# A change to a kernel

A Trainium2 kernel in Tile for eight cores. Each change is traced through the code before it is run; then its result is given, and at the end why.

## The inputs

From the reference program:

~~~python
D_MODEL = 1024
BATCH = 1
SEQ = 512
DEPTH = 1
CHUNK = 64
RET_HEADS = 8
RET_QK_DIM = 64
RET_V_DIM = 128
DSA_HEADS = 8
DSA_HEAD_DIM = 64
DSA_KV_LATENT = 128
IDX_HEADS = 8
IDX_DIM = 64
IDX_TOPK = 256
Q_BLOCK = 128
N_BUCKETS = 32
MAX_DISTANCE = 128
N_GROUPS = 4
EXPERTS_PER_GROUP = 4
N_EXPERTS = N_GROUPS * EXPERTS_PER_GROUP
EXPERT_FF = 256
EXPERT_TOPK = 2
MOE_BLOCK = 4096
ROPE_BASE = 10000.0
NORM_EPS = 1e-6
GN_EPS = 1e-5
IN_SPLITS = (RET_HEADS * RET_QK_DIM, RET_HEADS * RET_QK_DIM, RET_HEADS * RET_V_DIM, RET_HEADS * RET_V_DIM,
             DSA_HEADS * DSA_HEAD_DIM, DSA_KV_LATENT, IDX_HEADS * IDX_DIM, IDX_DIM, IDX_HEADS)
D_IN = sum(IN_SPLITS)
kernel_name = "chunk_causal_retention_dsa_hmoe_block"
_drawn_inputs = setup_float32
def setup_float32(seed: int = 0) -> dict:
    key = jax.random.key(0)
    ks = jax.random.split(key, 24)
    f = jnp.float32
    L, D = DEPTH, D_MODEL
    RV = RET_HEADS * RET_V_DIM
    DV = DSA_HEADS * DSA_HEAD_DIM
    def nrm(k, shape, scale):
        return jax.random.normal(k, shape, f) * scale
    def gain(k, shape):
        return 1.0 + 0.05 * jax.random.normal(k, shape, f)
    return {
        "x": nrm(ks[0], (BATCH, SEQ, D), 1.0),
        "c": nrm(ks[1], (BATCH, D), 1.0),
        "w_ada": nrm(ks[2], (L, D, 6 * D), 0.5 * D ** -0.5),
        "b_ada": nrm(ks[3], (L, 6 * D), 0.01),
        "norm_mix_g": gain(ks[4], (L, D)),
        "w_in": nrm(ks[5], (L, D, D_IN), D ** -0.5),
        "ret_gn_g": gain(ks[6], (L, RV)),
        "dsa_kv_norm_g": gain(ks[7], (L, DSA_KV_LATENT)),
        "w_dsa_kv_up": nrm(ks[8], (L, DSA_KV_LATENT, 2 * DSA_HEAD_DIM), DSA_KV_LATENT ** -0.5),
        "rel_bias": nrm(ks[9], (N_BUCKETS, DSA_HEADS), 0.5),
        "w_ret_out": nrm(ks[10], (L, RV, D), RV ** -0.5),
        "w_dsa_out": nrm(ks[11], (L, DV, D), DV ** -0.5),
        "w_gate": nrm(ks[12], (L, D, 2 * D), D ** -0.5),
        "b_gate": nrm(ks[13], (L, 2 * D), 0.01),
        "w_o": nrm(ks[14], (L, D, D), D ** -0.5),
        "norm_ffn_g": gain(ks[15], (L, D)),
        "w_group_router": nrm(ks[16], (L, D, N_GROUPS), D ** -0.5),
        "b_group_router": nrm(ks[17], (L, N_GROUPS), 0.01),
        "w_expert_router": nrm(ks[18], (L, D, N_EXPERTS), D ** -0.5),
        "b_expert_router": nrm(ks[19], (L, N_EXPERTS), 0.01),
        "w_exp_gate": nrm(ks[20], (L, N_EXPERTS, D, EXPERT_FF), D ** -0.5),
        "w_exp_up": nrm(ks[21], (L, N_EXPERTS, D, EXPERT_FF), D ** -0.5),
        "w_exp_down": nrm(ks[22], (L, N_EXPERTS, EXPERT_FF, D), EXPERT_FF ** -0.5),
        "norm_final_g": gain(ks[23], (D,)),
    }
def setup_float32(seed=0):
    import zlib
    import numpy as np
    out = dict(_drawn_inputs(seed))
    spreads = {}
    factors = {'b_ada': 4.94,
     'norm_mix_g': 3.725,
     'ret_gn_g': 8.0,
     'dsa_kv_norm_g': 8.0,
     'rel_bias': 4.734,
     'b_gate': 8.0,
     'norm_ffn_g': 3.402,
     'b_group_router': 8.0,
     'b_expert_router': 35.953}
    for name, (base, spread) in spreads.items():
        noise = np.random.default_rng([zlib.crc32(name.encode()), seed]).standard_normal(out[name].shape)
        drawn = base * np.exp(spread * noise) if base else spread * noise
        out[name] = __import__('jax').numpy.asarray(drawn.astype(out[name].dtype))
    for name, factor in factors.items():
        out[name] = (out[name] * factor).astype(out[name].dtype)
    return out
def setup_inputs():
    return {k: jnp.asarray(v).astype(jnp.bfloat16) for k, v in setup_float32(0).items()}
~~~

## The kernel

This version passes the check below. Parts that the changes do not touch are left out, as marked.

~~~python
import math
import ml_dtypes
import numpy as np
import concourse.bass as bass
from concourse import mybir
AF = mybir.ActivationFunctionType
ALU = mybir.AluOpType
AX = mybir.AxisListType
BF = mybir.dt.bfloat16
F16 = mybir.dt.float16
F32 = mybir.dt.float32
I16 = mybir.dt.int16
# ... lines 13 to 15 left out
NBIAS = 584
# ... lines 17 to 35 left out
def _tables():
# ... lines 37 to 39 left out
    E = np.zeros((128, 4, 128))
# ... lines 41 to 43 left out
    for par in range(2):
# ... lines 45 to 56 left out
    for par in range(2):
# ... lines 58 to 63 left out
    rs = np.zeros((128, 4, 64))
    for d in range(64):
        rs[d, 0, d] = 1
        rs[64 + d, 2, d] = 1
        s = d + 32 if d < 32 else d - 32
        sg = -1.0 if d < 32 else 1.0
        rs[s, 1, d] = sg
# ... lines 71 to 92 left out
    order = ["ones", "hm", "hq", "iota", "adm", "Em", "neg0", "perm", "rs", "cen", "cos", "sin"]
    for k in order:
# ... lines 95 to 97 left out
        parts.append(a)
    blob = np.concatenate(parts, 1).astype(np.float16)
    idb = np.eye(128).astype(ml_dtypes.bfloat16)
    dec = np.zeros((8, 128, 512))
    jl = np.arange(128)[:, None]
    il = np.arange(512)[None, :]
    for h in range(8):
        g = 1.0 - 2.0 ** (-5.0 - h)
        dec[h] = np.exp(np.log(g) * np.abs(il - jl)) * (il // 64 >= jl // 64) / 8.0
    hot = np.zeros((8, 32, NBIAS))
    m = np.arange(NBIAS)
    for c in range(8):
        hot[c, _rel_bucket(m - 455 - 8 * c), m] = 1
    gsel = np.zeros((8, 16, 256))
    for c in range(8):
        for e in range(2):
            gsel[c, 2 * c + e, e * 128 : (e + 1) * 128] = 1
# ... lines 115 to 121 stand in the diff
def kernel(tc, ins, outs):
    nc = tc.nc
    V, S, G, T, SP = nc.vector, nc.scalar, nc.gpsimd, nc.tensor, nc.sync
    blob_np, cols, ef_np, idb_np, dec_np, hot_np, gsel_np, coef_np = _tables()
    blob_d = nc.inline_tensor(blob_np, name="blob_tbl")
    ef_d = nc.inline_tensor(ef_np, name="ef_tbl")
# ... lines 128 to 130 left out
    gsel_d = nc.inline_tensor(gsel_np, name="gsel_tbl")
    coef_d = nc.inline_tensor(coef_np, name="coef_tbl")
    scr = nc.dram_tensor("bias_scr", [8, NBIAS], BF)
    x, out = ins["x"], outs[0]
    x2 = x.rearrange("b s d -> (b s) d")
    out2 = out.rearrange("b s d -> (b s) d")
    wada = ins["w_ada"].rearrange("l p d -> (l p) d")
    win = ins["w_in"].rearrange("l (k p) d -> p (l k) d", p=128)
    from contextlib import ExitStack
    with ExitStack() as es:
        sb = es.enter_context(tc.sbuf_pool(name="sb", bufs=1))
        pp = es.enter_context(tc.psum_pool(name="pp", bufs=4))
        def st(shape, dt, name):
            return sb.tile(shape, dt, name=name, tag=SHARE.get(name, name))
        def ps(shape, name, dt=F32, tag="ps"):
            return pp.tile(shape, dt, name=name, tag=tag)
        m1 = st([128, 16], F32, "m1"); m1g = st([128, 8, 16], F32, "m1g")
        m2 = st([128, 32], F32, "m2"); m2g = st([128, 8, 32], F32, "m2g")
        ikx = st([128, 64], F32, "ikx"); ikg = st([128, 8, 64], F32, "ikg")
        lax = st([128, 64], F16, "lax"); lag = st([128, 8, 64], F16, "lag")
# ... lines 151 to 164 stand in the diff
            cc.wait_inc(sems[i], inc, acquire=[dst])
        def a2a(dst, src, i):
            inc = cc.remote_dma_broadcast_einops(dst, src, remote_sem=sems[i], rearrange="R p S f -> S p R f")
            cc.wait_inc(sems[i], inc, acquire=[dst])
        def gate(ap):
            G.memset(ap, 0.0)
# ... lines 171 to 179 left out
        SP.dma_start(crow[:], ins["c"][:, :])
        S.dma_start(identb[:], idb_d[:, :])
        for nm_, r0, n in (("b_ada", 32, 48), ("norm_mix_g", 8, 8), ("norm_ffn_g", 16, 8), ("b_gate", 80, 2), ("ret_gn_g", 82, 1), ("dsa_kv_norm_g", 83, 1)):
            G.dma_start(vrow[r0:r0 + n], ins[nm_].rearrange("l (r d) -> (l r) d", d=128))
        wa1 = st([128, 2048], BF, "wa1")
        for a, b in ((0, 768), (768, 1408), (1408, 2048)):
            SP.dma_start(wa1[:, a:b], wada[:, a:b])
        pid = SP.partition_id()
        xo = st([64, 1024], BF, "xo")
        SP.dma_start(xo[:], x2.rearrange("(j c i) d -> c j i d", j=8, c=8)[bass.ds(pid, 1)].rearrange("o j i d -> (o j) i d"))
        wA = st([128, 8, 1224], BF, "wA")
        wdq, wdkv, wiq, wik, wiw = wA[:, :, 0:512], wA[:, :, 512:640], wA[:, :, 640:1152], wA[:, :, 1152:1216], wA[:, :, 1216:1224]
        for k in range(8):
            SP.dma_start(wA[:, k, 512:], win[:, k, 3584:4296])
        Ef = st([64, 512], F32, "Ef")
        SP.dma_start(Ef[:], ef_d[:, :])
        blob = st([128, blob_np.shape[1]], F16, "blob")
        nc2 = cols["Em"][0]
        nc3 = cols["cos"][0]
        SP.dma_start(blob[:, :nc2], blob_d[:, :nc2])
        def C(nm_):
            a, n = cols[nm_]
            return blob[:, a:a + n]
        coef = st([128, 2 * ROUNDS], F32, "coef")
        SP.dma_start(coef[:], coef_d[:, :])
        relb = st([32, 8], BF, "relb")
        SP.dma_start(relb[:], ins["rel_bias"][:, :])
        hot = st([32, NBIAS], BF, "hot")
# ... lines 208 to 213 stand in the diff
        mhalf = st([128, 8], F32, "mhalf")
        V.memset(mhalf[:], -0.5)
        V.memset(iqbd[:], 0.0)
        V.memset(dqbd[:], 0.0)
        V.memset(wsel[:], 0.0)
# ... lines 219 to 222 left out
        wps = ps([128, 256], "wps", tag="lg")
# ... lines 224 to 230 left out
        cth = st([128, 1], F32, "cth"); scT = st([128, 2], F16, "scT"); scF = st([128, 1], F32, "scF"); cT = st([128, 1], F32, "cT")
        S.activation(cth[:], cps[:], AF.Tanh, scale=0.5)
# ... lines 233 to 262 left out
        vT = st([128, 96], F32, "vT")
        V.tensor_copy(vT[:], vps[:])
        ident = st([128, 128], F16, "ident")
# ... lines 266 to 274 left out
        V.tensor_tensor(xn[:], xoT[:], gs1[:].unsqueeze(2).to_broadcast([128, 8, 64]), op=ALU.mult)
# ... lines 276 to 280 left out
        for a in range(2):
            ks = slice(4 * a, 4 * a + 4)
            V.tensor_tensor(xn[:, ks], xn[:, ks], rb[:].unsqueeze(1).to_broadcast([128, 4, 64]), op=ALU.mult)
        for a in range(2):
            ks = slice(4 * a, 4 * a + 4)
            V.tensor_tensor(u32[:, ks], xn[:, ks], mod1[:, 0, ks].unsqueeze(2).to_broadcast([128, 4, 64]), op=ALU.add)
            S.copy(uo[:, 0, ks], u32[:, ks])
        for a in range(2):
            ks = slice(4 * a, 4 * a + 4)
            V.tensor_tensor(uo[:, 1, ks], u32[:, ks], uo[:, 0, ks], op=ALU.subtract)
        ikp = ps([128, 64], "ikp")
        for a in range(2):
            for k in range(8):
                T.matmul(ikp[:], wikw[:, k].rearrange("p a b -> p (a b)"), uo[:, a, k], start=(a == 0 and k == 0), stop=(a == 1 and k == 7))
# ... lines 295 to 313 stand in the diff
            SP.dma_start(wg[:, a:b], ins["w_gate"].rearrange("l (k p) d -> p (l k) d", p=128)[:, a:b])
        ikf = ikg[:].rearrange("p c (j i) -> p j c i", j=8)
        iwp = ps([64, 8], "iwp")
        for a in range(2):
            for k in range(8):
                T.matmul(iwp[:], uo[:, a, k], wiw[:, k], start=(a == 0 and k == 0), stop=(a == 1 and k == 7))
        iw = st([64, 8], F32, "iw")
        V.tensor_copy(iw[:], iwp[:])
        qp = ps([128, 4, 4, 16], "iqp")
        for m in range(4):
# ... lines 324 to 335 stand in the diff
        V.tensor_reduce(wcol[:], wxm[:], axis=AX.X, op=ALU.add)
        for t in range(1, 4):
# ... lines 338 to 344 stand in the diff
            if t % 2:
# ... lines 346 to 362 stand in the diff
        V.tensor_tensor(rng[:], mx[:], mn[:], op=ALU.subtract)
        V.tensor_scalar(rng[:], rng[:], 1.001, 1e-25, op0=ALU.mult, op1=ALU.max)
        V.reciprocal(rsc[:], rng[:])
        V.scalar_tensor_tensor(mn[:], rng[:], -1e-3, mn[:], op0=ALU.mult, op1=ALU.add)
        vf = st([128, 512], F32, "vf")
        V.scalar_tensor_tensor(vf[:], scp[:], mn[:], C("adm"), op0=ALU.subtract, op1=ALU.mult)
# ... lines 369 to 376 left out
        for r in range(ROUNDS):
            hstep = float(5 ** (ROUNDS - 1 - r))
            V.tensor_scalar(jk[:, 0], vi[:], thr[:, 0:1], 0.0, op0=ALU.is_ge, op1=ALU.add, accum_out=cnt[:, 0:1])
            if r < ROUNDS - 1:
                V.tensor_scalar(An[:], coef[:, 2 * r + 2:2 * r + 4], lo[:], None, op0=ALU.add)
# ... lines 382 to 388 left out
            if r < ROUNDS - 1:
                V.scalar_tensor_tensor(thr[:], oth[:].to_broadcast([128, 2]), hstep, t2[:], op0=ALU.mult, op1=ALU.add)
            V.scalar_tensor_tensor(lo[:], oth[:], hstep, lo2[:], op0=ALU.mult, op1=ALU.add)
        chi = st([128, 2], F32, "chi"); t8 = st([128, 8], F32, "t8s"); j8 = st([128, 8], F32, "j8"); th = st([128, 1], F32, "th")
        V.tensor_scalar(lo2[:], lo[:], 0.5, None, op0=ALU.add)
# ... lines 394 to 399 left out
        V.tensor_scalar(chi[:, 0:1], chi[:, 0:1], -1.0, 127.0, op0=ALU.mult, op1=ALU.add)
        V.tensor_scalar(chi[:, 0:1], chi[:, 0:1], 7.0, None, op0=ALU.min)
        V.scalar_tensor_tensor(j8[:], C("iota"), chi[:, 0:1], t8[:], op0=ALU.is_equal, op1=ALU.mult, accum_out=th[:])
        msk = st([128, 512], F16, "msk")
        V.tensor_scalar(msk[:], vf[:], th[:], NEG, op0=ALU.is_lt, op1=ALU.mult)
        E = C("Em")
        def uk(k):
            return uG[:, :, k]
        bgh = st([128, 2], F32, "bgh")
# ... lines 409 to 438 stand in the diff
                T.matmul(qp2[:, m].rearrange("p a b -> p (a b)"), wdq[:, k, m * 128:(m + 1) * 128], uo[:, 0, k], start=(k == 0), stop=(k == 7))
# ... lines 440 to 495 stand in the diff
        S.copy(dkT[:], dkp[:])
        dvp = ps([128, 4, 128], "dvp")
        for t in range(4):
# ... lines 499 to 520 stand in the diff
            lg = ps([128, W], f"lg{t}", tag="lg")
            T.matmul(lg[:], dqbd[:, t].rearrange("p a b c -> p (a b c)"), dkT[:, :W], start=True, stop=False)
            T.matmul(lg[:], C("perm"), ush[:, 384 - 128 * t:384 - 128 * t + W], start=False, stop=False)
# ... lines 524 to 548 stand in the diff
        G.tensor_scalar(rmu[:, 0], rsum[:], 1.0 / 128, 1e-5, op0=ALU.mult, op1=ALU.add)
# ... lines 550 to 599 stand in the diff
        V.tensor_tensor(m2f, m2f, vT[:, 48:80], op=ALU.add)
        g1h = st([128, 8], F32, "g1h")
# ... lines 602 to 651 stand in the diff
        dgx = st([64, 64], F32, "dgx")
        V.tensor_scalar(dgx[:], identf[0:64, 0:64], mse[:, 1:2], None, op0=ALU.mult)
# ... lines 654 to 663 stand in the diff
        brf = st([1, 20], F32, "brf")
        G.tensor_copy(brf[:], brt[:])
        rp_ = ps([64, 20], "rp_")
        for k in range(8):
            T.matmul(rp_[:], u2f[:, k], wrf[:, k], start=(k == 0), stop=False)
# ... lines 669 to 674 left out
        S.activation(ge[:], gl[:, 0:4], AF.Exp, bias=gmx[:], accum_out=gse[:])
        gm = st([64, 4], F32, "gm")
        V.tensor_scalar(gm[:], gl[:, 0:4], gmx[:], 0.0, op0=ALU.add, op1=ALU.is_lt)
        el = st([64, 4, 4], F32, "el")
        V.scalar_tensor_tensor(el[:], gm[:].unsqueeze(2).to_broadcast([64, 4, 4]), -1e30, gl[:, 4:20].rearrange("p (a b) -> p a b", a=4), op0=ALU.mult, op1=ALU.add)
# ... lines 680 to 684 left out
        S.activation(ee[:], el[:].rearrange("p a b -> p (a b)"), AF.Exp, bias=nv1[:])
        ew = st([64, 16], F32, "ew"); es1 = st([64, 1], F32, "es1")
        V.scalar_tensor_tensor(ew[:], el[:].rearrange("p a b -> p (a b)"), t8[:, 1:2], ee[:], op0=ALU.is_ge, op1=ALU.mult, accum_out=es1[:])
        V.tensor_tensor(gpr[:], es1[:], gse[:], op=ALU.mult)
        V.reciprocal(gpr[:], gpr[:])
        gts = st([64, 16], F16, "gts")
        V.tensor_scalar(gts[:], ew[:], gpr[:], None, op0=ALU.mult)
        G.tensor_copy(h16[:], h[:])
        hps = [ps([64, 512], f"hps{i}") for i in range(2)]
        hid = st([128, 4, 512], BF, "hid")
# ... lines 695 to 724 stand in the diff
        for d in range(8):
            yp = ps([128, 8, 64], f"yp{d}", tag="lg")
            for i in range(4):
                T.matmul(yp[:].rearrange("p a b -> p (a b)"), w2[:, i // 2, i % 2, d * 128:(d + 1) * 128], hid[:, i], start=(i == 0), stop=(i == 3))
            (V.tensor_copy if d % 2 else S.copy)(yst[:, d // 4, :, d % 4], yp[:])
            if d % 4 == 3:
                i = d // 4
                a2a(yr[i][:].rearrange("p r k q -> p r (k q)"), yst[:, i].rearrange("p r k q -> p r (k q)"), 9 + i)
        hfg = st([64, 2, 512], F32, "hfg")
        sj = st([64, 512], BF, "sj")
        fs = st([64, 4], F32, "fs")
        for i in range(2):
            for k in range(4):
                for r in range(8):
                    T.matmul(hps[i][:, k * 128:(k + 1) * 128], yr[i][:, r, k], g2d[:, 4 * i + k], start=False, stop=(k == 3 and r == 7))
            S.activation(sj[:], hps[i][:], AF.Square, accum_out=fs[:, i:i + 1])
            V.tensor_tensor(hfg[:, i], hps[i][:], gfin[:, i * 512:(i + 1) * 512], op=ALU.mult)
        G.tensor_tensor(fs[:, 2:3], fs[:, 0:1], fs[:, 1:2], op=ALU.add)
        G.tensor_scalar(fs[:, 2:3], fs[:, 2:3], 1.0 / 1024, 1e-6, op0=ALU.mult, op1=ALU.add)
# ... lines 744 to 750 stand in the diff
~~~

## The check

Each version is built for the chip and then run in the instruction-level simulator with its race detector on. The run must end, and the outputs must be finite and agree with the reference within bounds. A version can fail by a data race, a semaphore race, a deadlock, NaN or inf, wrong values, a read of memory that it has not written, or a refusal by the build. The simulator fills memory that was never written with NaN and refuses most reads of bytes that still belong to an earlier tile. Tile gives a tile its slot at its first write; tiles of one tag take their slots in the order in which the code first writes them, while other ready work may be reordered; a deadlock over slots is found when the kernel is built.

## Change 1, to the kernel above

~~~diff
--- before.py
+++ after.py
@@ -115,7 +115,7 @@
     bf = ml_dtypes.bfloat16
     return blob, cols, E.reshape(128, 512)[:64].astype(np.float32), idb, dec.astype(np.float16), hot.astype(bf), gsel.astype(np.float16), coef.astype(np.float32)
 SHARE = dict(
-    rl="C8", wa2="C8", w2="C8", ys="D8", wvgg="D8", wa1="G4", hfg="I4", wA="E20", wo="E20", wret="F16", w13="F16", wdo="B8",
+    rl="C8", wa2="C8", w2="C8", ys="D8", wvgg="D8", wa1="G4", hfg="I4", wA="E20", wo="E20", wdo="B8",
     P="G4", hid="G4", sl="H4", PT="I4", hb="I4", sd="H4",
     hf="f2a", u32="f2a", mixa="f2a", hgf="f2b", xn="f2b", mixb="f2b", junk="f2c", vf="f2c", vm="f2d", xoT="f2g", Ef="f2e", gb="f2e",
 )
@@ -151,14 +151,14 @@
         uo = st([128, 2, 8, 64], F16, "uo"); uG = st([128, 8, 8, 64], F16, "uG")
         rt_s = st([128, 8, 64], F16, "rt_s"); rt_r = st([128, 8, 64], F16, "rt_r")
         gt_s = st([128, 8, 2, 64], F16, "gt_s"); gt_r = st([128, 8, 2, 64], F16, "gt_r")
-        u2 = st([128, 8, 64], BF, "u2"); ug = st([128, 8, 8, 64], BF, "ug")
+        u2 = [st([128, 4, 64], BF, f"u2{i}") for i in range(2)]; ug = [st([128, 8, 4, 64], BF, f"ug{i}") for i in range(2)]
         gT = st([16, 64], F16, "gT"); gTg = st([16, 8, 64], F16, "gTg")
         yr = [st([128, 8, 4, 64], BF, f"yr{i}") for i in range(2)]
-        os_ = st([64, 1024], BF, "os_"); og = st([64, 8, 1024], BF, "og")
+        os_ = st([64, 1024], BF, "os_"); og = nc.dram_tensor("og_dram", [64, 8, 1024], BF)
         cc = es.enter_context(tc.collective(
             replica_groups=ALL,
-            shared_outs=[t[:] for t in (m1g, m2g, ikg, lag, uG, rt_r, gt_r, ug, gTg, yr[0], yr[1], og)],
-            sems=12))
+            shared_outs=[t[:] for t in (m1g, m2g, ikg, lag, uG, rt_r, gt_r, ug[0], ug[1], gTg, yr[0], yr[1])] + [og[:, :, :]],
+            sems=13))
         sems = list(cc.sems)
         def gather(dst, src, i):
             inc = cc.remote_dma_broadcast_einops(dst, src, remote_sem=sems[i], repeat="R p f -> S p R f")
@@ -208,6 +208,9 @@
         SP.dma_start(hot[:], hot_d[bass.ds(pid, 1)].rearrange("o b m -> b (o m)"))
         wkv = st([128, 128], BF, "wkv")
         SP.dma_start(wkv[:], ins["w_dsa_kv_up"].rearrange("l p d -> p (l d)"))
+        wqk = st([128, 8, 2, 64], BF, "wqk")
+        for s in range(2):
+            SP.dma_start(wqk[:, :, s], win[:, :, s * 512:(s + 1) * 512].rearrange("p k (c d) -> p k c d", c=8)[:, :, bass.ds(pid, 1), :].rearrange("p k o d -> p k (o d)"))
         iqbd = st([128, 4, 2, 4, 16], F32, "iqbd")
         dqbd = st([128, 4, 2, 4, 16], F16, "dqbd")
         wsel = st([128, 4, 4, 2, 16], F32, "wsel")
@@ -295,19 +298,22 @@
         S.copy(ikx[:], ikp[:])
         gather(ikg[:], ikx[:], 1)
         gather(uG[:].rearrange("p r k q -> p r (k q)"), uo[:, 0].rearrange("p k q -> p (k q)"), 2)
-        wqk = st([128, 8, 2, 64], BF, "wqk")
-        gate(wqk[0:1, 0, 0, 0:2])
-        for s in range(2):
-            SP.dma_start(wqk[:, :, s], win[:, :, s * 512:(s + 1) * 512].rearrange("p k (c d) -> p k c d", c=8)[:, :, bass.ds(pid, 1), :].rearrange("p k o d -> p k (o d)"))
+        gate(blob[0:1, nc2:nc2 + 2])
+        def loadw(dst, src, nk, wid):
+            for k in range(0, nk, 2):
+                SP.dma_start(dst[:, k, 0:704], src[:, k, 0:704])
+                SP.dma_start(dst[:, k + 1, 0:704], src[:, k + 1, 0:704])
+                SP.dma_start(dst[:, k:k + 2, 704:wid], src[:, k:k + 2, 704:wid])
         wvgg = st([128, 8, 4, 128], BF, "wvgg")
         wvg = wvgg[:, :, 0:2]
         wg = wvgg[:, :, 2:4].rearrange("p k a b -> p k (a b)")
-        for s in range(2):
+        SP.dma_start(blob[:, nc2:nc3], blob_d[:, nc2:nc3])
+        for s in (1, 0):
             SP.dma_start(wvg[:, :, s], win[:, :, 1024 + s * 1024:2048 + s * 1024].rearrange("p k (c d) -> p k c d", c=8)[:, :, bass.ds(pid, 1), :].rearrange("p k o d -> p k (o d)"))
+            if s:
+                SP.dma_start(blob[:, nc3:], blob_d[:, nc3:])
         for k in range(0, 8, 2):
-            SP.dma_start(wdq[:, k:k + 2], win[:, k:k + 2, 3072:3584])
-        SP.dma_start(blob[:, nc3:], blob_d[:, nc3:])
-        SP.dma_start(blob[:, nc2:nc3], blob_d[:, nc2:nc3])
+            SP.dma_start(wA[:, k:k + 2, 0:512], win[:, k:k + 2, 3072:3584])
         dec = st([128, 512], F16, "dec")
         SP.dma_start(dec[:], dec_d[bass.ds(pid, 1)].rearrange("o p f -> p (o f)"))
         for a, b in ((0, 3), (3, 6), (6, 8)):
@@ -324,12 +330,21 @@
             for a in range(2):
                 for k in range(8):
                     T.matmul(qp[:, m].rearrange("p a b -> p (a b)"), wiq[:, k, m * 128:(m + 1) * 128], uo[:, a, k], start=(a == 0 and k == 0), stop=(a == 1 and k == 7))
+            if m % 2:
+                for par in range(2):
+                    pr = slice(par * 64, par * 64 + 64)
+                    S.copy(iqbd[pr, :, par, m - 1:m + 1], qp[pr, m - 1:m + 1].rearrange("p m t q -> p t m q"))
         wx = ps([128, 4, 8], "wx")
         for t in range(1, 4):
             T.matmul(wx[:, t], Ef[:, t * 128:(t + 1) * 128], iw[:], start=True, stop=True)
-        for par in range(2):
-            pr = slice(par * 64, par * 64 + 64)
-            (V.tensor_copy if par else S.copy)(iqbd[pr, :, par], qp[pr].rearrange("p m t q -> p t m q"))
+        kvp = ps([64, 128], "kvp")
+        for k in range(8):
+            T.matmul(kvp[:], uo[:, 0, k], wdkv[:, k], start=(k == 0), stop=(k == 7))
+        kss = st([64, 1], F32, "kss"); kms = st([64, 1], F32, "kms"); krs = st([64, 1], F32, "krs"); jk2 = st([64, 128], BF, "jk2")
+        S.activation(jk2[:], kvp[:], AF.Square, accum_out=kss[:])
+        G.tensor_scalar(kms[:], kss[:], 1.0 / 128, 1e-6, op0=ALU.mult, op1=ALU.add)
+        G.tensor_tensor(krs[:], kms[:], mhalf[0:64, 0:1], op=ALU.pow)
+        lat = st([64, 128], F16, "lat")
         wxm = st([128, 3, 8], F32, "wxm")
         V.tensor_tensor(wxm[:], wx[:, 1:4], C("hm").unsqueeze(1).to_broadcast([128, 3, 8]), op=ALU.mult)
         wcol = st([128, 3], F32, "wcol")
@@ -338,7 +353,7 @@
             V.tensor_scalar(wsel[:, t, t], C("hq").unsqueeze(1).to_broadcast([128, 2, 16]), wcol[:, t - 1:t], None, op0=ALU.mult)
         rl = st([128, 4, 512], F32, "rl")
         scp = ps([128, 512], "scp")
-        for t in (3, 2, 1):
+        def spm(t):
             W = 128 * (t + 1)
             sp_ = ps([128, W], f"sp{t}", tag="lg")
             T.matmul(sp_[:], iqbd[:, t].rearrange("p a b c -> p (a b c)"), ikf[:, 0:2 * (t + 1)], start=True, stop=True)
@@ -346,17 +361,20 @@
                 S.activation(rl[:, t, :W], sp_[:], AF.Relu)
             else:
                 V.tensor_scalar(rl[:, t, :W], sp_[:], 0.0, None, op0=ALU.max)
-        kvp = ps([64, 128], "kvp")
-        for k in range(8):
-            T.matmul(kvp[:], uo[:, 0, k], wdkv[:, k], start=(k == 0), stop=(k == 7))
-        kss = st([64, 1], F32, "kss"); kms = st([64, 1], F32, "kms"); krs = st([64, 1], F32, "krs"); jk2 = st([64, 128], BF, "jk2")
-        S.activation(jk2[:], kvp[:], AF.Square, accum_out=kss[:])
-        G.tensor_scalar(kms[:], kss[:], 1.0 / 128, 1e-6, op0=ALU.mult, op1=ALU.add)
-        G.tensor_tensor(krs[:], kms[:], mhalf[0:64, 0:1], op=ALU.pow)
-        lat = st([64, 128], F16, "lat")
-        for t in (3, 2, 1):
+        def scm(t):
             W = 128 * (t + 1)
             T.matmul(scp[:, :W], wsel[:, t].rearrange("p a b c -> p (a b c)"), rl[:, t, :W], start=(t == 3), stop=(t == 1))
+        spm(3)
+        spm(2)
+        S.activation(lat[:], kvp[:], AF.Copy, scale=krs[:])
+        scm(3)
+        spm(1)
+        scm(2)
+        ltp = ps([128, 64], "ltp", F16)
+        T.transpose(ltp[:], lat[:], ident[0:64, 0:64])
+        S.activation(lax[:], ltp[:], AF.Copy, scale=vT[:, 83:84])
+        gather(lag[:], lax[:], 3)
+        scm(1)
         mn = st([128, 1], F32, "mn"); mx = st([128, 1], F32, "mx"); rng = st([128, 1], F32, "rng"); rsc = st([128, 1], F32, "rsc")
         V.tensor_reduce(mn[:], scp[:], axis=AX.X, op=ALU.min)
         V.tensor_reduce(mx[:], scp[:], axis=AX.X, op=ALU.max)
@@ -409,30 +427,53 @@
         G.tensor_scalar(bgh[:], vT[:, 80:82], 0.5, None, op0=ALU.mult)
         gnh = st([128, 1], F32, "gnh")
         G.tensor_scalar(gnh[:], vT[:, 82:83], 0.5, None, op0=ALU.mult)
-        qkp = ps([128, 512], "qkp")
+        wk2 = st([128, 2, 64], BF, "wk2"); wv2 = st([128, 2, 64], BF, "wv2")
+        G.tensor_copy(wk2[:], wkv[:, 0:64].unsqueeze(1).to_broadcast([128, 2, 64]))
+        G.tensor_copy(wv2[:], wkv[:, 64:128].unsqueeze(1).to_broadcast([128, 2, 64]))
+        qkp = ps([128, 512], "qkp", tag="lg")
         for k in range(8):
             T.matmul(qkp[:], wqk[:, k].rearrange("p a b -> p (a b)"), uk(k), start=(k == 0), stop=(k == 7))
-        S.activation(lat[:], kvp[:], AF.Copy, scale=krs[:])
         qkr = st([128, 512], F16, "qkr")
         S.copy(qkr[:].rearrange("p (j c i) -> p j c i", j=8, c=8), qkp[:].rearrange("p (c j i) -> p j c i", j=8, c=8))
         qc = st([128, 512], F16, "qc"); qs = st([128, 512], F16, "qs")
         G.tensor_tensor(qc[:], qkr[:], C("cos"), op=ALU.mult)
         G.tensor_tensor(qs[:], qkr[:], C("sin"), op=ALU.mult)
-        ltp = ps([128, 64], "ltp", F16)
-        T.transpose(ltp[:], lat[:], ident[0:64, 0:64])
-        S.activation(lax[:], ltp[:], AF.Copy, scale=vT[:, 83:84])
-        gather(lag[:], lax[:], 3)
-        gp_ = ps([128, 512], "gp_")
+        ubs = st([8, NBIAS], BF, "ubs")
+        for a, b in ((0, 512), (512, NBIAS)):
+            up = ps([8, b - a], f"up{a}", tag="lg")
+            T.matmul(up[:], relb[:], hot[:, a:b], start=True, stop=True)
+            S.copy(ubs[:, a:b], up[:])
+        ush = st([128, 512], BF, "ush")
+        sv = scr[:, :]
+        S.dma_start(scr[:, :], ubs[:])
+        for jj in range(2):
+            G.dma_start(ush[64 * jj:64 * jj + 64], bass.AP(tensor=sv.tensor, offset=64 * jj, ap=[[1, 8], [NBIAS, 8], [1, 512]]))
+        gp_ = ps([128, 512], "gp_", tag="lg")
         for k in range(8):
             T.matmul(gp_[:], wvg[:, k, 1], uk(k), start=(k == 0), stop=(k == 7))
         gth = st([128, 512], F16, "gth"); gf = st([128, 512], F16, "gf")
         S.activation(gth[:], gp_[:], AF.Tanh, scale=0.5)
         S.activation(gf[:], gp_[:], AF.Copy, scale=gnh[:])
-        ubs = st([8, NBIAS], BF, "ubs")
-        for a, b in ((0, 512), (512, NBIAS)):
-            up = ps([8, b - a], f"up{a}")
-            T.matmul(up[:], relb[:], hot[:, a:b], start=True, stop=True)
-            S.copy(ubs[:, a:b], up[:])
+        sg = st([128, 512], F16, "sg")
+        G.tensor_tensor(sg[:], gth[:], gf[:], op=ALU.mult)
+        G.tensor_tensor(sg[:], sg[:], gf[:], op=ALU.add)
+        vp = ps([128, 512], "vp")
+        for k in range(8):
+            T.matmul(vp[:], wvg[:, k, 0], uk(k), start=(k == 0), stop=(k == 7))
+        latT = st([128, 8, 8, 8], F16, "latT")
+        S.copy(latT[:], lag[:].rearrange("p c (j i) -> p j c i", j=8))
+        rvT = st([128, 512], F16, "rvT")
+        S.copy(rvT[:].rearrange("p (j c i) -> p j c i", j=8, c=8), vp[:].rearrange("p (c j i) -> p j c i", j=8, c=8))
+        rsm = C("rs").rearrange("p (a b) -> p a b", a=4)
+        qkT = []
+        for a in range(2):
+            rp = ps([64, 512], f"rp{a}")
+            T.matmul(rp[:], rsm[:, 2 * a], qc[:], start=True, stop=False)
+            T.matmul(rp[:], rsm[:, 2 * a + 1], qs[:], start=False, stop=True)
+            q_ = st([64, 512], F16, f"qkT{a}")
+            S.copy(q_[:], rp[:])
+            qkT.append(q_)
+        latf = latT[:].rearrange("p a b c -> p (a b c)")
         qp2 = ps([128, 4, 4, 16], "dqp")
         for m in range(4):
             for k in range(8):
@@ -440,56 +481,28 @@
         for par in range(2):
             pr = slice(par * 64, par * 64 + 64)
             S.mul(dqbd[pr, :, par], qp2[pr].rearrange("p m t q -> p t m q"), 0.125)
-        SP.dma_start(scr[:, :], ubs[:])
-        ush = st([128, 512], BF, "ush")
-        sv = scr[:, :]
-        def loadw(dst, src, nk, wid):
-            for k in range(0, nk, 2):
-                SP.dma_start(dst[:, k, 0:704], src[:, k, 0:704])
-                SP.dma_start(dst[:, k + 1, 0:704], src[:, k + 1, 0:704])
-                SP.dma_start(dst[:, k:k + 2, 704:wid], src[:, k:k + 2, 704:wid])
         wa2 = st([128, 4096], BF, "wa2")
+        wret = st([128, 8, 1024], BF, "wret")
+        loadw(wret, ins["w_ret_out"].rearrange("l (k p) d -> p (l k) d", p=128), 8, 1024)
         for a in range(0, 4096, 1024):
             SP.dma_start(wa2[:, a:a + 1024], wada[:, 2048 + a:3072 + a])
-            if a == 1024:
-                for jj in range(2):
-                    SP.dma_start(ush[64 * jj:64 * jj + 64], bass.AP(tensor=sv.tensor, offset=64 * jj, ap=[[1, 8], [NBIAS, 8], [1, 512]]))
-        wret = st([128, 8, 1024], BF, "wret")
-        loadw(wret, ins["w_ret_out"].rearrange("l (k p) d -> p (l k) d", p=128), 8, 1024)
         wdo = st([128, 4, 1024], BF, "wdo")
         loadw(wdo, ins["w_dsa_out"].rearrange("l (k p) d -> p (l k) d", p=128), 4, 1024)
+        wrt = st([128, 8, 20], BF, "wrt")
         wo = st([128, 8, 1024], BF, "wo")
         loadw(wo, ins["w_o"].rearrange("l (k p) d -> p (l k) d", p=128), 8, 1024)
-        wrt = st([128, 8, 20], BF, "wrt")
-        SP.dma_start(wrt[:, :, 0:4], ins["w_group_router"].rearrange("l (k p) d -> p (l k) d", p=128))
-        SP.dma_start(wrt[:, :, 4:20], ins["w_expert_router"].rearrange("l (k p) d -> p (l k) d", p=128))
-        brt = st([1, 20], BF, "brt")
-        SP.dma_start(brt[:, 0:4], ins["b_group_router"][:, :])
-        SP.dma_start(brt[:, 4:20], ins["b_expert_router"][:, :])
-        gsel = st([16, 256], F16, "gsel")
-        SP.dma_start(gsel[:], gsel_d[bass.ds(pid, 1)].rearrange("o b m -> b (o m)"))
-        gfin = st([64, 1024], BF, "gfin")
-        gfa = ins["norm_final_g"][:]
-        SP.dma_start(gfin[:], bass.AP(tensor=gfa.tensor, offset=0, ap=[[0, 64], [1, 1024]]))
         sd = st([128, 4, 512], F16, "sd")
-        sg = st([128, 512], F16, "sg")
-        G.tensor_tensor(sg[:], gth[:], gf[:], op=ALU.mult)
-        G.tensor_tensor(sg[:], sg[:], gf[:], op=ALU.add)
-        wk2 = st([128, 2, 64], BF, "wk2"); wv2 = st([128, 2, 64], BF, "wv2")
-        G.tensor_copy(wk2[:], wkv[:, 0:64].unsqueeze(1).to_broadcast([128, 2, 64]))
-        G.tensor_copy(wv2[:], wkv[:, 64:128].unsqueeze(1).to_broadcast([128, 2, 64]))
-        rsm = C("rs").rearrange("p (a b) -> p a b", a=4)
-        qkT = []
-        for a in range(2):
-            rp = ps([64, 512], f"rp{a}")
-            T.matmul(rp[:], rsm[:, 2 * a], qc[:], start=True, stop=False)
-            T.matmul(rp[:], rsm[:, 2 * a + 1], qs[:], start=False, stop=True)
-            q_ = st([64, 512], F16, f"qkT{a}")
-            S.copy(q_[:], rp[:])
-            qkT.append(q_)
-        latT = st([128, 8, 8, 8], F16, "latT")
-        S.copy(latT[:], lag[:].rearrange("p c (j i) -> p j c i", j=8))
-        latf = latT[:].rearrange("p a b c -> p (a b c)")
+        for t in range(4):
+            W = 512 - 128 * t
+            rsp = ps([128, W], f"rsp{t}")
+            T.matmul(rsp[:], qkT[1][:, t * 128:(t + 1) * 128], qkT[0][:, t * 128:], start=True, stop=True)
+            S.copy(sd[:, t, :W], rsp[:])
+            G.tensor_tensor(sd[:, t, :W], sd[:, t, :W], dec[:, :W], op=ALU.mult)
+        rvp = ps([128, 4, 128], "rvp")
+        for t in range(4):
+            T.matmul(rvp[:, t], rvT[:, t * 128:(t + 1) * 128], C("cen"), start=True, stop=True)
+        rv = st([128, 4, 128], F16, "rv")
+        S.copy(rv[:], rvp[:])
         dkp = ps([128, 512], "dkp")
         T.matmul(dkp[:], wk2[:].rearrange("p a b -> p (a b)"), latf, start=True, stop=True)
         dkT = st([128, 512], F16, "dkT")
@@ -499,22 +512,9 @@
             T.matmul(dvp[:, t], latf[:, t * 128:(t + 1) * 128], wv2[:].rearrange("p a b -> p (a b)"), start=True, stop=True)
         v2 = st([128, 4, 128], F16, "v2")
         S.copy(v2[:], dvp[:])
-        for t in range(4):
-            W = 512 - 128 * t
-            rsp = ps([128, W], f"rsp{t}")
-            T.matmul(rsp[:], qkT[1][:, t * 128:(t + 1) * 128], qkT[0][:, t * 128:], start=True, stop=True)
-            S.copy(sd[:, t, :W], rsp[:])
-            G.tensor_tensor(sd[:, t, :W], sd[:, t, :W], dec[:, :W], op=ALU.mult)
-        vp = ps([128, 512], "vp")
-        for k in range(8):
-            T.matmul(vp[:], wvg[:, k, 0], uk(k), start=(k == 0), stop=(k == 7))
-        rvT = st([128, 512], F16, "rvT")
-        S.copy(rvT[:].rearrange("p (j c i) -> p j c i", j=8, c=8), vp[:].rearrange("p (c j i) -> p j c i", j=8, c=8))
-        rvp = ps([128, 4, 128], "rvp")
-        for t in range(4):
-            T.matmul(rvp[:, t], rvT[:, t * 128:(t + 1) * 128], C("cen"), start=True, stop=True)
-        rv = st([128, 4, 128], F16, "rv")
-        S.copy(rv[:], rvp[:])
+        gg0 = ps([128, 8, 64], "gg0")
+        for k in range(8):
+            T.matmul(gg0[:], wg[:, k, 0:128], uk(k), start=(k == 0), stop=(k == 7))
         lgs = []
         for t in range(4):
             W = 128 * (t + 1)
@@ -524,25 +524,10 @@
             if t == 0:
                 T.matmul(lg[:], E[:, 0:128], C("neg0"), start=False, stop=True)
             lgs.append(lg)
-        def gates(m):
-            gg = ps([128, 8, 64], f"gg{m}")
-            for k in range(8):
-                T.matmul(gg[:], wg[:, k, m * 128:(m + 1) * 128], uk(k), start=(k == 0), stop=(k == 7))
-            S.activation(gt_s[:, :, m], gg[:], AF.Tanh, bias=bgh[:, m:m + 1], scale=0.5)
-        mps2 = ps([128, 32, 2], "mps2")
-        for m in range(32):
-            T.matmul(mps2[:, m], wa2[:, m * 128:(m + 1) * 128], scT[:], start=True, stop=True)
-        m2t = st([128, 32, 2], F32, "m2t")
-        S.copy(m2t[:], mps2[:])
-        G.tensor_tensor(m2[:], m2t[:, :, 0], m2t[:, :, 1], op=ALU.add)
-        gather(m2g[:], m2[:], 6)
-        for t in (3, 2, 1):
-            T.matmul(lgs[t][:], E[:, t * 128:(t + 1) * 128], msk[:, :128 * (t + 1)], start=False, stop=True)
         rop = ps([128, 4, 128], "rop")
         for m in range(4):
             for t in range(m + 1):
                 T.matmul(rop[:, m], sd[:, t, (m - t) * 128:(m - t + 1) * 128], rv[:, t], start=(t == 0), stop=(t == m))
-        gates(0)
         rsum = st([128, 4], F32, "rsum"); rjk = st([128, 128], BF, "rjk"); rmu = st([128, 2, 4], F32, "rmu")
         for m in range(4):
             S.activation(rjk[:], rop[:, m], AF.Square, accum_out=rsum[:, m:m + 1])
@@ -550,50 +535,107 @@
         G.tensor_tensor(rmu[:, 1], rmu[:, 0], mhalf[:, 0:4], op=ALU.pow)
         on = st([128, 4, 128], F16, "on")
         S.copy(on[:], rop[:])
+        for t in (3, 2, 1):
+            T.matmul(lgs[t][:], E[:, t * 128:(t + 1) * 128], msk[:, :128 * (t + 1)], start=False, stop=True)
         P = st([128, 4, 512], F16, "P")
         nm = st([128, 4], F32, "nm"); sm = st([128, 4], F32, "sm"); ri = st([128, 4], F32, "ri")
         dgr = st([128, 4, 128], F16, "dgr")
         PT = st([128, 4, 4, 128], F16, "PT")
-        op_ = ps([128, 4, 2, 4, 16], "op_")
+        rdg = st([128, 4, 128], F16, "rdg")
+        onp = ps([128, 512], "onp")
         order = (3, 2, 1, 0)
+        def rden(t):
+            V.reciprocal(ri[:, t:t + 1], sm[:, t:t + 1])
+            V.tensor_scalar(dgr[:, t], ident[:], ri[:, t:t + 1], None, op0=ALU.mult)
         for t in order:
             W = 128 * (t + 1)
             V.tensor_reduce(nm[:, t:t + 1], lgs[t][:], axis=AX.X, op=ALU.max, negate=True)
             S.activation(P[:, t, :W], lgs[t][:], AF.Exp, bias=nm[:, t:t + 1], accum_out=sm[:, t:t + 1])
-        rdg = st([128, 4, 128], F16, "rdg")
+            if t == 1:
+                rden(3)
+        mps2 = ps([128, 32, 2], "mps2")
+        for m in range(32):
+            T.matmul(mps2[:, m], wa2[:, m * 128:(m + 1) * 128], scT[:], start=True, stop=True)
         for m in range(4):
             V.tensor_scalar(rdg[:, m], ident[:], rmu[:, 1, m:m + 1], None, op0=ALU.mult)
-        onp = ps([128, 512], "onp")
+            if m == 1:
+                rden(2)
+        op_ = ps([128, 4, 2, 4, 16], "op_")
+        def trp(t):
+            ptp = ps([128, t + 1, 128], f"ptp{t}", tag="lg")
+            for k in range(t + 1):
+                T.matmul(ptp[:, k], P[:, t, k * 128:(k + 1) * 128], dgr[:, t], start=True, stop=True)
+            (S.copy if t in (3, 1) else V.tensor_copy)(PT[:, t, 0:t + 1], ptp[:])
+        def pv(t):
+            for k in range(t + 1):
+                T.matmul(op_[:, t].rearrange("p a b c -> p (a b c)"), v2[:, k], PT[:, t, k], start=(k == 0), stop=(k == t))
+        trp(3)
         for m in range(4):
             T.matmul(onp[:, m * 128:(m + 1) * 128], on[:, m], rdg[:, m], start=True, stop=True)
         V.tensor_tensor(rt_s[:].rearrange("p c (j i) -> p j c i", j=8), onp[:].rearrange("p (j c i) -> p j c i", j=8, c=8),
                         sg[:].rearrange("p (c j i) -> p j c i", j=8, c=8), op=ALU.mult)
         a2a(rt_r[:], rt_s[:], 4)
+        rden(1)
+        rden(0)
+        trp(2)
+        trp(1)
+        trp(0)
+        S.activation(gt_s[:, :, 0], gg0[:], AF.Tanh, bias=bgh[:, 0:1], scale=0.5)
         gg1 = ps([128, 8, 64], "gg1")
+        for k in range(4):
+            T.matmul(gg1[:], wg[:, k, 128:256], uk(k), start=(k == 0), stop=False)
         for t in order:
-            W = 128 * (t + 1)
-            V.reciprocal(ri[:, t:t + 1], sm[:, t:t + 1])
-            V.tensor_scalar(dgr[:, t], ident[:], ri[:, t:t + 1], None, op0=ALU.mult)
-            ptp = ps([128, t + 1, 128], f"ptp{t}")
-            for k in range(t + 1):
-                T.matmul(ptp[:, k], P[:, t, k * 128:(k + 1) * 128], dgr[:, t], start=True, stop=True)
-            (S.copy if t in (3, 1) else V.tensor_copy)(PT[:, t, 0:t + 1], ptp[:])
-            if t in (3, 2):
-                for k in range(4 * (3 - t), 4 * (3 - t) + 4):
-                    T.matmul(gg1[:], wg[:, k, 128:256], uk(k), start=(k == 0), stop=(k == 7))
-        for t in order:
-            for k in range(t + 1):
-                T.matmul(op_[:, t].rearrange("p a b c -> p (a b c)"), v2[:, k], PT[:, t, k], start=(k == 0), stop=(k == t))
+            pv(t)
+        for k in range(4, 8):
+            T.matmul(gg1[:], wg[:, k, 128:256], uk(k), start=False, stop=(k == 7))
+        odT = st([128, 4, 4, 16], F16, "odT")
+        for par in range(2):
+            pr = slice(par * 64, par * 64 + 64)
+            S.copy(odT[pr].rearrange("p m t q -> p t m q"), op_[pr, :, par])
         S.activation(gt_s[:, :, 1], gg1[:], AF.Tanh, bias=bgh[:, 1:2], scale=0.5)
         a2a(gt_r[:].rearrange("p r m q -> p r (m q)"), gt_s[:].rearrange("p r m q -> p r (m q)"), 5)
+        m2t = st([128, 32, 2], F32, "m2t")
+        V.tensor_copy(m2t[:], mps2[:])
+        V.tensor_tensor(m2[:], m2t[:, :, 0], m2t[:, :, 1], op=ALU.add)
+        gather(m2g[:], m2[:], 6)
         yrp = ps([128, 8, 64], "yrp")
         for d in range(8):
             for k in range(8):
                 T.matmul(yrp[:, d], wret[:, k, d * 128:(d + 1) * 128], rt_r[:, k], start=(k == 0), stop=(k == 7))
-        odT = st([128, 4, 4, 16], F16, "odT")
-        for par in range(2):
-            pr = slice(par * 64, par * 64 + 64)
-            (V.tensor_copy if par else S.copy)(odT[pr].rearrange("p m t q -> p t m q"), op_[pr, :, par])
+        ydp = ps([128, 8, 64], "ydp")
+        for d in range(8):
+            for k in range(4):
+                T.matmul(ydp[:, d], wdo[:, k, d * 128:(d + 1) * 128], odT[:, k].rearrange("p a b -> p (a b)"), start=(k == 0), stop=(k == 3))
+        SP.dma_start(wrt[:, :, 0:4], ins["w_group_router"].rearrange("l (k p) d -> p (l k) d", p=128))
+        SP.dma_start(wrt[:, :, 4:20], ins["w_expert_router"].rearrange("l (k p) d -> p (l k) d", p=128))
+        brt = st([1, 20], BF, "brt")
+        SP.dma_start(brt[:, 0:4], ins["b_group_router"][:, :])
+        SP.dma_start(brt[:, 4:20], ins["b_expert_router"][:, :])
+        gsel = st([16, 256], F16, "gsel")
+        SP.dma_start(gsel[:], gsel_d[bass.ds(pid, 1)].rearrange("o b m -> b (o m)"))
+        w13 = st([128, 2, 2, 8, 256], BF, "w13")
+        w1, w3 = w13[:, 0], w13[:, 1]
+        gfin = st([64, 1024], BF, "gfin")
+        gfa = ins["norm_final_g"][:]
+        w2 = st([128, 2, 2, 1024], BF, "w2")
+        for e in range(2):
+            for a, b in ((0, 3), (3, 6), (6, 8)):
+                SP.dma_start(w1[:, e, a:b], ins["w_exp_gate"][0, e].rearrange("(k p) f -> p k f", p=128)[:, a:b])
+            for a, b in ((0, 3), (3, 6), (6, 8)):
+                SP.dma_start(w3[:, e, a:b], ins["w_exp_up"][0, e].rearrange("(k p) f -> p k f", p=128)[:, a:b])
+        for e in range(2):
+            for f in range(2):
+                SP.dma_start(w2[:, e, f], ins["w_exp_down"][0, e, f * 128:(f + 1) * 128])
+        SP.dma_start(gfin[:], bass.AP(tensor=gfa.tensor, offset=0, ap=[[0, 64], [1, 1024]]))
+        gv = gt_r[:].rearrange("p r m q -> p (r m) q")
+        mixa = st([128, 8, 64], F32, "mixa")
+        V.scalar_tensor_tensor(mixa[:], gv[:, 0:8], 1.0, yrp[:], op0=ALU.add, op1=ALU.mult)
+        mixb = st([128, 8, 64], F32, "mixb")
+        mix = st([128, 8, 64], F16, "mix")
+        for a in range(2):
+            ks = slice(4 * a, 4 * a + 4)
+            V.scalar_tensor_tensor(mixb[:, ks], gv[:, 8 + 4 * a:12 + 4 * a], 1.0, ydp[:, ks], op0=ALU.add, op1=ALU.mult)
+            (V if a else G).tensor_tensor(mix[:, ks], mixa[:, ks], mixb[:, ks], op=ALU.add)
         mod2 = st([128, 4, 8], F32, "mod2")
         m2f = mod2[:].rearrange("p s k -> p (s k)")
         V.tensor_reduce(m2f, m2g[:].rearrange("p r m -> p m r"), axis=AX.X, op=ALU.add)
@@ -602,50 +644,24 @@
         V.tensor_scalar(g1h[:], mod2[:, 0], 0.5, None, op0=ALU.mult)
         gs2 = st([128, 8], F32, "gs2")
         V.scalar_tensor_tensor(gs2[:], mod2[:, 2], 1.0, vT[:, 16:24], op0=ALU.add, op1=ALU.mult)
-        g2d = st([128, 8, 128], F16, "g2d")
-        for k in range(8):
-            G.tensor_scalar(g2d[:, k], ident[:], mod2[:, 3, k:k + 1], None, op0=ALU.mult)
-        gv = gt_r[:].rearrange("p r m q -> p (r m) q")
-        mixa = st([128, 8, 64], F32, "mixa")
-        V.scalar_tensor_tensor(mixa[:], gv[:, 0:8], 1.0, yrp[:], op0=ALU.add, op1=ALU.mult)
-        w13 = st([128, 2, 2, 8, 256], BF, "w13")
-        w1, w3 = w13[:, 0], w13[:, 1]
-        for e in range(2):
-            for a, b in ((0, 3), (3, 6), (6, 8)):
-                SP.dma_start(w1[:, e, a:b], ins["w_exp_gate"][0, e].rearrange("(k p) f -> p k f", p=128)[:, a:b])
-            for a, b in ((0, 3), (3, 6), (6, 8)):
-                SP.dma_start(w3[:, e, a:b], ins["w_exp_up"][0, e].rearrange("(k p) f -> p k f", p=128)[:, a:b])
-        w2 = st([128, 2, 2, 1024], BF, "w2")
-        for e in range(2):
-            for f in range(2):
-                SP.dma_start(w2[:, e, f], ins["w_exp_down"][0, e, f * 128:(f + 1) * 128])
-        ydp = ps([128, 8, 64], "ydp")
-        for d in range(8):
-            for k in range(4):
-                T.matmul(ydp[:, d], wdo[:, k, d * 128:(d + 1) * 128], odT[:, k].rearrange("p a b -> p (a b)"), start=(k == 0), stop=(k == 3))
-        mixb = st([128, 8, 64], F32, "mixb")
-        mix = st([128, 8, 64], F16, "mix")
-        for a in range(2):
-            ks = slice(4 * a, 4 * a + 4)
-            V.scalar_tensor_tensor(mixb[:, ks], gv[:, 8 + 4 * a:12 + 4 * a], 1.0, ydp[:, ks], op0=ALU.add, op1=ALU.mult)
-            V.tensor_tensor(mix[:, ks], mixa[:, ks], mixb[:, ks], op=ALU.add)
         aop = ps([128, 8, 64], "aop")
-        for d in range(8):
-            for k in range(8):
-                T.matmul(aop[:, d], wo[:, k, d * 128:(d + 1) * 128], mix[:, k], start=(k == 0), stop=(k == 7))
+        for a in range(2):
+            for d in range(8):
+                for k in range(4 * a, 4 * a + 4):
+                    T.matmul(aop[:, d], wo[:, k, d * 128:(d + 1) * 128], mix[:, k], start=(d == 0 and k == 0), stop=(d == 7 and k == 7))
         h = st([128, 8, 64], F32, "h")
         ht = st([128, 8, 64], F32, "ht")
         sq = st([128, 8, 64], BF, "sq")
+        hg = st([128, 8, 64], F32, "hg")
+        sp2 = ps([64, 1], "ssp2")
         for a in range(2):
             ks = slice(4 * a, 4 * a + 4)
             V.tensor_tensor(ht[:, ks], aop[:, ks], g1h[:, ks].unsqueeze(2).to_broadcast([128, 4, 64]), op=ALU.mult)
             V.tensor_tensor(h[:, ks], ht[:, ks], xoT[:, ks], op=ALU.add)
             S.activation(sq[:, ks], h[:, ks], AF.Square)
-        hg = st([128, 8, 64], F32, "hg")
+            for k in range(4 * a, 4 * a + 4):
+                T.matmul(sp2[:], sq[:, k], C("ones")[:, 0:1], start=(k == 0), stop=(k == 7))
         V.tensor_tensor(hg[:], h[:], gs2[:].unsqueeze(2).to_broadcast([128, 8, 64]), op=ALU.mult)
-        sp2 = ps([64, 1], "ssp2")
-        for k in range(8):
-            T.matmul(sp2[:], sq[:, k], C("ones")[:, 0:1], start=(k == 0), stop=(k == 7))
         mse = st([64, 2], F32, "mse")
         S.activation(mse[:, 0:1], sp2[:], AF.Copy, bias=1e-6, scale=1.0 / 1024)
         G.tensor_tensor(mse[:, 1:2], mse[:, 0:1], mhalf[0:64, 0:1], op=ALU.pow)
@@ -654,10 +670,13 @@
         rbx = ps([128, 64], "rbx")
         T.matmul(rbx[:], onesf[0:64, :], dgx[:], start=True, stop=True)
         u2f = st([128, 8, 64], F32, "u2f")
-        V.tensor_tensor(hg[:], hg[:], rbx[:].unsqueeze(1).to_broadcast([128, 8, 64]), op=ALU.mult)
-        V.tensor_tensor(u2[:], hg[:], mod2[:, 1].unsqueeze(2).to_broadcast([128, 8, 64]), op=ALU.add)
-        gather(ug[:].rearrange("p r k q -> p r (k q)"), u2[:].rearrange("p k q -> p (k q)"), 7)
+        for a in range(2):
+            ks = slice(4 * a, 4 * a + 4)
+            V.tensor_tensor(hg[:, ks], hg[:, ks], rbx[:].unsqueeze(1).to_broadcast([128, 4, 64]), op=ALU.mult)
+            V.tensor_tensor(u2[a][:], hg[:, ks], mod2[:, 1, ks].unsqueeze(2).to_broadcast([128, 4, 64]), op=ALU.add)
+            gather(ug[a][:].rearrange("p r k q -> p r (k q)"), u2[a][:].rearrange("p k q -> p (k q)"), 7 + 5 * a)
         V.tensor_tensor(u2f[:], hg[:], mod2[:, 1].unsqueeze(2).to_broadcast([128, 8, 64]), op=ALU.add)
+        g2d = st([128, 8, 128], F16, "g2d")
         h16 = st([128, 8, 64], F16, "h16")
         wrf = st([128, 8, 20], F32, "wrf")
         G.tensor_copy(wrf[:], wrt[:])
@@ -695,30 +714,39 @@
         gb = st([128, 2, 512], BF, "gb")
         sl = st([128, 4, 512], BF, "sl")
         hb = st([128, 4, 512], BF, "hb")
-        for e in range(2):
-            for f in range(2):
-                i = 2 * e + f
-                pa = ps([128, 512], f"pa{i}", tag="lg")
-                pb = ps([128, 512], f"pb{i}", tag="lg")
-                for k in range(8):
-                    T.matmul(pa[:], w1[:, e, k, f * 128:(f + 1) * 128], ug[:, :, k], start=(k == 0), stop=(k == 7))
-                if i == 0:
-                    gtp = ps([16, 64], "gtp", F16)
-                    T.transpose(gtp[:], gts[:], ident[0:64, 0:64])
-                    V.tensor_copy(gT[:], gtp[:])
-                    gather(gTg[:], gT[:], 8)
-                for k in range(8):
-                    T.matmul(pb[:], w3[:, e, k, f * 128:(f + 1) * 128], ug[:, :, k], start=(k == 0), stop=(k == 7))
-                S.activation(sl[:, i], pa[:], AF.Silu)
-                V.tensor_tensor(hb[:, i], pb[:], sl[:, i], op=ALU.mult)
-                if i == 1:
-                    for e2 in range(2):
-                        gbp = ps([128, 512], f"gbp{e2}")
-                        T.matmul(gbp[:], gsel[:, e2 * 128:(e2 + 1) * 128], gTg[:].rearrange("p r q -> p (r q)"), start=True, stop=True)
-                        S.copy(gb[:, e2], gbp[:])
-                    V.tensor_tensor(hid[:, 0], hb[:, 0], gb[:, 0], op=ALU.mult)
-                if i >= 1:
-                    V.tensor_tensor(hid[:, i], hb[:, i], gb[:, e], op=ALU.mult)
+        pabs = {}
+        def mm(i, w, ks):
+            e, f = i // 2, i % 2
+            if 0 in ks:
+                pabs[i, w] = ps([128, 512], f"p{w}{i}", tag="lg")
+            for k in ks:
+                T.matmul(pabs[i, w][:], (w1, w3)[w][:, e, k, f * 128:(f + 1) * 128], ug[k // 4][:, :, k % 4], start=(k == 0), stop=(k == 7))
+        for ks in (range(0, 4), range(4, 8)):
+            for i in range(2):
+                for w in range(2):
+                    mm(i, w, ks)
+                    if ks[0] == 0 and i == 1 and w == 1:
+                        gtp = ps([16, 64], "gtp", F16)
+                        T.transpose(gtp[:], gts[:], ident[0:64, 0:64])
+                        V.tensor_copy(gT[:], gtp[:])
+                        gather(gTg[:], gT[:], 8)
+        for k in range(8):
+            G.tensor_scalar(g2d[:, k], ident[:], mod2[:, 3, k:k + 1], None, op0=ALU.mult)
+        for i in range(4):
+            e = i // 2
+            if i >= 2:
+                for w in range(2):
+                    mm(i, w, range(8))
+            S.activation(sl[:, i], pabs[i, 0][:], AF.Silu)
+            V.tensor_tensor(hb[:, i], pabs[i, 1][:], sl[:, i], op=ALU.mult)
+            if i == 1:
+                for e2 in range(2):
+                    gbp = ps([128, 512], f"gbp{e2}")
+                    T.matmul(gbp[:], gsel[:, e2 * 128:(e2 + 1) * 128], gTg[:].rearrange("p r q -> p (r q)"), start=True, stop=True)
+                    S.copy(gb[:, e2], gbp[:])
+                V.tensor_tensor(hid[:, 0], hb[:, 0], gb[:, 0], op=ALU.mult)
+            if i >= 1:
+                V.tensor_tensor(hid[:, i], hb[:, i], gb[:, e], op=ALU.mult)
         for k in range(8):
             T.matmul(hps[k // 4][:, (k % 4) * 128:(k % 4 + 1) * 128], h16[:, k], ident[:], start=(k % 4 == 0), stop=False)
         yst = st([128, 2, 8, 4, 64], BF, "ys")
@@ -744,7 +772,7 @@
         G.tensor_tensor(fs[:, 3:4], fs[:, 2:3], mhalf[0:64, 0:1], op=ALU.pow)
         V.tensor_scalar(os_[:, 0:512], hfg[:, 0], fs[:, 3:4], None, op0=ALU.mult)
         S.activation(os_[:, 512:1024], hfg[:, 1], AF.Copy, scale=fs[:, 3:4])
-        gather(og[:], os_[:], 11)
+        gather(og[:, :, :], os_[:], 11)
         ov = out2.rearrange("(j c i) d -> c j i d", j=8, c=8)
         for r in range(8):
             (SP, S)[r % 2].dma_start(ov[r], og[:, r])
~~~

### Trace

1. The diff in order.
- SHARE: `wret` and `w13` leave tag F16 and take their own slots.
- Collective: `u2` and `ug` become pairs, `og` becomes a DRAM tensor, `sems` goes 12 to 13.
- `wqk` loads earlier. The gate moves to `blob[0:1, nc2:nc2 + 2]`, and the `blob`, `wvg` and `wdq` loads are reordered.
- `iqbd` is copied in halves. `kvp`, `lat`, `ltp` and gather 3 move into the score section.
- `qkp`, `up*`, `gp_` and `ptp*` move to tag lg. The bias DMAs move to S and G.
- Retention, gates, softmax, PV and gather 6 are reordered.
- `aop` becomes k-half outer with one start; `sp2` is interleaved.
- Gather 7 splits into 7 and 12. Expert matmuls hold four banks; `g2d` moves.
- `og` is gathered into DRAM and read from there.

2. Space. `wret` is 8·1024·2 = 16384 bytes per partition, and `w13` is 2·2·8·256·2 = 16384. They shared 16384 and now take 32768. `og` was 8·1024·2 = 16384 in SBUF and leaves. The `ug` halves are 8·4·64·2 = 4096 each against 8192 before; the `u2` halves are 512 each against 1024. `wqk` only moves. Net growth is zero.

3. Semaphore indices. `7 + 5 * a` gives 7 and 12; the others are 1 to 6, 8, 9, 10 and 11 (0 lies in unprinted lines). Index 12 exists with `sems=13`. Does any wait meet another gather's increment? Each `wait_inc(sems[i], inc, acquire=[dst])` keeps an index of its own.

4. Gate and blob. `G.memset` writes two f16 elements of row 0 at nc2, and `SP.dma_start(blob[:, nc2:nc3], ...)` overwrites them. That write-after-write is tracked on the tile. First readers of Em, `perm`, `rs`, `cen`, `cos` and `sin` follow both loads in code. `wqk` is written before `qkp` under the same name, from a `pid` already defined.

5. `iqbd` halves. At m=1, S reads `qp[pr, 0:2]`; then T starts m=2 in the same bank. The Trainium skill says a start clears bits and not data, so slices 0 and 1 survive; the same-bank pair of engines is serialized within the tile. Shapes: `iqbd[pr, :, par, 0:2]` is [64,4,2,16], and the rearranged source is [64,4,2,16]. At m=3 slices 2:4 follow. All four m are covered for both halves.

6. Score section, tag ps. First-write order is iqp, wx, kvp, scp, ltp. When `ltp` comes, iqp and wx have been read out by copies earlier in code; `kvp` is read by `lat`, which `ltp` itself needs. Slots suffice. `scp` starts at t=3 with W=512 and later adds W=384 and 256; `ltp` sits in another bank, so its clear does not reach `scp`. `krs`, `vT` and `ident` are written earlier.

7. Bias path. S writes `scr`, then G reads with offset 64·jj. The largest index is 64 + 7 + 7·584 + 511 = 4670, below 4672. Does the change of queue lose order? The reader is an access on the same DRAM tensor, a tracked dependency; neither version rested on queue order, since both ends were DMAs that the same queue does not order.

8. Tag lg. `sp3, sp2, sp1, qkp, up0, up512, gp_` each have readers before the next reuse needs them. `lg0` to `lg3` then hold all four. `ptp3` needs a freed slot. The exponentials on lg3, lg2, lg1 and lg0 need only the msk matmuls, which precede `trp(3)` on T. No cycle.

9. Tag ps in the middle. Order of first writes: gg0, rop, mps2, onp, gg1, op_, yrp, ydp. With gg0, rop, mps2 and onp in place, gg1 takes rop's slot, since `on` and the squares are issued before. `op_` needs onp or gg0: onp is freed by `rt_s`, whose inputs `sg` and `onp` wait on nothing later; gg0 by the first tanh, behind PT copies that precede `pv` on T. `yrp` finds one more. `mps2` is freed by `m2t` on V, whose predecessors need only gts-independent work already issued on T. No cycle.

10. Shared SBUF slots. C8 goes rl, wa2, w2: wa2 waits on `scm(1)`, w2 on the mps2 matmuls, both ahead in code. E20: `wo` waits on wA, whose last reader `dqp` precedes it and whose loads stand earlier on SP. H4: sd, then sl. I4: PT, hb, hfg. SP blocked on a slot withholds nothing that the releasing reader needs, since wa2, wret and wdq are queued ahead.

11. `aop`. Start holds only at d=0, k=0, clearing the whole 2 KiB bank. For d=1, k=0 the bits are clear, so it overwrites; k=1 to 3 add. In the second half, k=4 to 7 add for every d; d=7, k=7 stops. Columns are disjoint, as the Trainium skill's first idiom requires. `sp2` lies in another bank and starts at k=0, stops at k=7. `mix` for a=0 on G reads only SBUF, which GpSimd may.

12. Experts. `mm(0,0), mm(0,1), mm(1,0), mm(1,1)` with k 0..3 hold four lg slots, the ptp tiles being consumed. The second pass adds k 4..7 from `ug[1]`, `k % 4` giving 0..3. For i=2, Silu and the product on i=0 have been issued and free two slots. `rhs` is [128,8,64] = 512 columns. `gtp` and `gbp` use ps, and `hps` is first written after them. `g2d` is written before its read in the final sum.

13. `og`. The gather writes `og[:, :, :]`, [64,8,1024], from `os_` [64,1024]; it is listed in `shared_outs`. Is the read of `og[:, r]` on SP and S ordered after remote arrival? `wait_inc(..., acquire=[dst])` names that very tensor, and all eight r are written by the eight ranks. No tile slot is involved, so no earlier owner exists. The Trainium skill allows a remote DMA into HBM. Whether the collective object accepts a DRAM output is not visible, and no printed line refuses it.

14. Weighing. No fault followed from the steps. The riskiest new access is the DRAM `og` read after the remote writes; `cc.wait_inc(sems[i], inc, acquire=[dst])` closes it. Next is `aop` with its single start, closed by the bank-wide clear. A pass is the forecast.

Verdict before the run: it passes the check (chance of passing: 82 in 100).

### Result

The version passed the check.

## Why change 1 passed

A near version deadlocked:

~~~text
concourse.bass_interp.DeadlockException: Deadlock detected!
Tile rl_497 (needed by I-501, InstActivation from kernel.py::371) is waiting for a slot of tag 'C8' of pool 'sb' (bufs=1); all of that tag's slots are held by wa2_342.
Tile wo_368 (needed by I-369, InstDMACopy from kernel.py::304) is waiting for a slot of tag 'E20' of pool 'sb' (bufs=1); all of that tag's slots are held by wA_152.
If the tiles on a line above must be live at the same time, raise bufs= for their tag or give some of them another tag.
Core 0, ins I-370, InstDMACopy from kernel.py::305 deadlocked waiting for instruction I-369, InstDMACopy from kernel.py::304 to start in instruction I-370
[cut]
~~~

From that version to this one:

~~~diff
--- before.py
+++ after.py
@@ -319,14 +319,4 @@
         for a, b in ((0, 3), (3, 6), (6, 8)):
             SP.dma_start(wg[:, a:b], ins["w_gate"].rearrange("l (k p) d -> p (l k) d", p=128)[:, a:b])
-        wa2 = st([128, 4096], BF, "wa2")
-        wret = st([128, 8, 1024], BF, "wret")
-        loadw(wret, ins["w_ret_out"].rearrange("l (k p) d -> p (l k) d", p=128), 8, 1024)
-        for a in range(0, 4096, 1024):
-            SP.dma_start(wa2[:, a:a + 1024], wada[:, 2048 + a:3072 + a])
-        wdo = st([128, 4, 1024], BF, "wdo")
-        loadw(wdo, ins["w_dsa_out"].rearrange("l (k p) d -> p (l k) d", p=128), 4, 1024)
-        wrt = st([128, 8, 20], BF, "wrt")
-        wo = st([128, 8, 1024], BF, "wo")
-        loadw(wo, ins["w_o"].rearrange("l (k p) d -> p (l k) d", p=128), 8, 1024)
         ikf = ikg[:].rearrange("p c (j i) -> p j c i", j=8)
         iwp = ps([64, 8], "iwp")
@@ -492,4 +482,14 @@
             pr = slice(par * 64, par * 64 + 64)
             S.mul(dqbd[pr, :, par], qp2[pr].rearrange("p m t q -> p t m q"), 0.125)
+        wa2 = st([128, 4096], BF, "wa2")
+        wret = st([128, 8, 1024], BF, "wret")
+        loadw(wret, ins["w_ret_out"].rearrange("l (k p) d -> p (l k) d", p=128), 8, 1024)
+        for a in range(0, 4096, 1024):
+            SP.dma_start(wa2[:, a:a + 1024], wada[:, 2048 + a:3072 + a])
+        wdo = st([128, 4, 1024], BF, "wdo")
+        loadw(wdo, ins["w_dsa_out"].rearrange("l (k p) d -> p (l k) d", p=128), 4, 1024)
+        wrt = st([128, 8, 20], BF, "wrt")
+        wo = st([128, 8, 1024], BF, "wo")
+        loadw(wo, ins["w_o"].rearrange("l (k p) d -> p (l k) d", p=128), 8, 1024)
         sd = st([128, 4, 512], F16, "sd")
         for t in range(4):
~~~

The fragile place is tag C8, with one slot shared by `rl`, `wa2` and `w2`, and tag E20, shared by `wA` and `wo`. By the setting's rule, tiles of one tag are first written in code order. Here `wa2 = st(...)` and its loads stand after `spm` and `scm`, so `rl` takes C8 first, the last `scm` releases it, and `wa2` follows. `wo` is loaded after the `dqp` matmuls, the last readers of `wA`.

The near version had the same loads before `ikf`. Its message says `rl_497` waits for C8 "held by wa2_342" and `wo_368` waits for E20 "held by wA_152". `wa2` is released only by the `mps2` matmuls. Those write a tile of tag `ps` that comes after `scp`, and `scp` needs `rl`. Meanwhile I-370 waits for I-369 to start, so the queue of loads stands behind `wo`. The release of `wA` needs `dqp`, which the code places after the score section. The message names the slots and holders; the link through `mps2` and `scp` is likely, read from the code.

The other risk is `aop` with its single start. The Trainium skill says a start clears the written bits of the whole bank and that a clear bit means overwrite, so each column group begins fresh. The rows of `og` are read under `acquire=[dst]`, which makes this core's later reads of it wait for the count.

On a chip. No chip run of this version is shown, and a pass in the simulator leaves that open.

The trace in hindsight. The forecast was right. Step 10 decided it: it orders `rl`, `wa2`, `w2` on C8 and `wA`, `wo` on E20, the two tags in the near version's message. Step 8 is false where it says the exponentials on all four tiles "need only the msk matmuls": `lg0` gets no mask matmul but `C("neg0")`, and each exponential also needs its `nm` from `V.tensor_reduce`. These come earlier in the code, so the conclusion stands. Step 6 is inexact where it says that `wx` is read out by a copy: its reader is the `V.tensor_tensor` that writes `wxm`, which also stands before `ltp`, so the slot is still freed. Step 14 put the DRAM `og` first as the riskiest access, although the order of loads was the closer danger. The result settles step 13's open doubt for this build and simulator: a DRAM output in `shared_outs` is accepted.

To carry over. When weight loads are moved in a kernel whose one-slot tags are shared, check for each tag that the earlier tile is first written, and all its readers stand, before the later tile's first load in the code.
